# A change to a kernel

A Trainium2 kernel in raw Bass. Each change is traced through the code before it is run; then its result is given, and at the end why.

## The inputs

From the reference program:

~~~python
D_MODEL = 1024
BATCH = 1
SEQ = 512
DEPTH = 1
DEC_BATCH = 8
DEC_SEQ = 8
PAST_LEN = 4096
PAGE_SIZE = 128
GLA_HEADS = 4
GLA_DK = (D_MODEL // 2) // GLA_HEADS
GLA_DV = D_MODEL // GLA_HEADS
GLA_GATE_RANK = 16
GLA_TAU = 16.0
HGRN_EXPAND = 128
HGRN_HEADS = D_MODEL // HGRN_EXPAND
HGRN_DV = D_MODEL // HGRN_HEADS
LB_FLOOR = 1e-20
D_FF = ((8 * D_MODEL // 3 + 255) // 256) * 256
CHUNK = 64
EPS = 1e-6
SPLIT_SIZES = (
    GLA_HEADS * GLA_DK,
    GLA_HEADS * GLA_DK,
    GLA_HEADS * GLA_DV,
    GLA_HEADS * GLA_DV,
    GLA_GATE_RANK,
    HGRN_HEADS * HGRN_EXPAND,
    HGRN_HEADS * HGRN_EXPAND,
    HGRN_HEADS * HGRN_DV,
    HGRN_HEADS * HGRN_DV,
    D_MODEL,
    D_MODEL,
)
D_IN = sum(SPLIT_SIZES)
kernel_name = "gla_hgrn2_parallel_decoder_step"
_drawn_inputs = setup_inputs
def setup_inputs(seed: int = 0) -> dict:
    key = jax.random.key(seed)
    ks = jax.random.split(key, 16)
    f32 = jnp.float32
    nrm = lambda k, s, sc: jax.random.normal(k, s, f32) * sc
    gain = lambda k, s: 1.0 + 0.05 * jax.random.normal(k, s, f32)
    return {
        "x_prompt": nrm(ks[0], (BATCH, SEQ, D_MODEL), 1.0),
        "x_sample": nrm(ks[1], (DEC_BATCH, DEC_SEQ, D_MODEL), 1.0),
        "state_gla": nrm(ks[2], (DEPTH, DEC_BATCH, GLA_HEADS, GLA_DK, GLA_DV), 0.5),
        "state_hgrn": nrm(ks[3], (DEPTH, DEC_BATCH, HGRN_HEADS, HGRN_EXPAND, HGRN_DV), 0.5),
        "norm_mix_pre": gain(ks[4], (DEPTH, D_MODEL)),
        "norm_mix_post": gain(ks[5], (DEPTH, D_MODEL)),
        "norm_ffn_pre": gain(ks[6], (DEPTH, D_MODEL)),
        "norm_ffn_post": gain(ks[7], (DEPTH, D_MODEL)),
        "w_in": nrm(ks[8], (DEPTH, D_MODEL, D_IN), D_MODEL ** -0.5),
        "gla_w_lr2": nrm(ks[9], (DEPTH, GLA_GATE_RANK, GLA_HEADS * GLA_DK), GLA_GATE_RANK ** -0.5),
        "gla_b_lr": nrm(ks[10], (DEPTH, GLA_HEADS * GLA_DK), 0.1),
        "gla_onorm": gain(ks[11], (DEPTH, GLA_DV)),
        "hgrn_lb": nrm(ks[12], (DEPTH, HGRN_HEADS * HGRN_EXPAND), 0.5),
        "hgrn_onorm": gain(ks[13], (DEPTH, HGRN_DV)),
        "w_out": nrm(ks[14], (DEPTH, D_MODEL, D_MODEL), D_MODEL ** -0.5),
        "w_ffn_in": nrm(jax.random.fold_in(ks[15], 0), (DEPTH, D_MODEL, 2 * D_FF), D_MODEL ** -0.5),
        "w_ffn_out": nrm(jax.random.fold_in(ks[15], 1), (DEPTH, D_FF, D_MODEL), D_FF ** -0.5),
    }
def setup_inputs(seed=0):
    import zlib
    import numpy as np
    out = dict(_drawn_inputs(seed))
    spreads = {}
    factors = {}
    for name, (base, spread) in spreads.items():
        noise = np.random.default_rng([zlib.crc32(name.encode()), seed]).standard_normal(out[name].shape)
        drawn = base * np.exp(spread * noise) if base else spread * noise
        out[name] = __import__('jax').numpy.asarray(drawn.astype(out[name].dtype))
    for name, factor in factors.items():
        out[name] = (out[name] * factor).astype(out[name].dtype)
    return out
~~~

## The kernel

This version passes the check below. Parts that the changes do not touch are left out, as marked.

~~~python
from contextlib import ExitStack
import concourse.bass as bass
import concourse.mybir as mybir
ALU = mybir.AluOpType
ACT = mybir.ActivationFunctionType
F32 = mybir.dt.float32
F32R = mybir.dt.float32r
I32 = mybir.dt.int32
P = 128
D = 1024
KT = D // P
TP, NB, SL = 512, 8, 8
# ... lines 13 to 16 left out
NC = TP // C
# ... lines 18 to 91 left out
def build(nc, x_prompt, x_sample, state_gla, state_hgrn, norm_mix_pre, norm_mix_post, norm_ffn_pre,
# ... lines 93 to 97 left out
    def sem(name):
        return keep.enter_context(nc.semaphore(name))
# ... lines 100 to 110 left out
    ps = keep.enter_context(nc.psum_tensor("ps", [P, 8, 512], F32))
    def proj(u):
        return ps[:, 2 * (u % 2):2 * (u % 2) + 2, 0:HT]
    def out_bank(half, c):
        return ps[:, OUT_BANK[half][c], :]
    def slot(r):
        return ps[:, 4 + 2 * (r % 2):6 + 2 * (r % 2), :].rearrange("p a b -> p (a b)")
# ... lines 118 to 127 left out
    consts = sem("consts")
# ... lines 129 to 135 left out
    turned = sem("turned")
    x_hi_s = sem("x_hi_s")
# ... lines 138 to 202 left out
    A = lambda name, shape, dt=F32: sb(name, shape, dt, sa)
# ... lines 204 to 222 left out
    ones = A("ones", [P, P])
# ... lines 224 to 239 left out
    gain_rows = ps[:, 6:8, :].rearrange("p a b -> p (a b)")
    glr_out = ps[:, 4:6, 0:HT]
    def turned_x(c):
        return ps[:, 2 * (c % 3):2 * (c % 3) + 2, :].rearrange("p a b -> p (a b)").rearrange("p (k t) -> p k t", k=KT)[:, :, 0:tok(c)]
# ... lines 244 to 291 left out
    def _(sp):
# ... lines 293 to 312 left out
    def _(pool):
        n = 0
        for t in (ident, ones, mask, rowm):
            ins = nc.gpsimd.memset(t[:], 0.0 if t is ident else 1.0)
            ins.then_inc(consts, 1)
            n += 1
        pool.wait_ge(consts, n)
        nc.gpsimd.affine_select(out=ident[:], in_=ident[:], compare_op=ALU.not_equal, fill=1.0, base=0,
                                pattern=[[-1, P]], channel_multiplier=1).then_inc(consts, 1)
# ... lines 322 to 331 left out
        pool.wait_ge(consts, n)
        for i, L in enumerate(LEVELS):
            m = mask[:, i, :].rearrange("p (a r) -> p a r", r=L)
            nc.gpsimd.affine_select(out=m, in_=m, compare_op=ALU.is_ge, fill=0.0, base=0,
                                    pattern=[[-2 * L, C // 2 // L], [0, L]], channel_multiplier=1).then_inc(consts, 1)
            n += 1
            pool.wait_ge(consts, n)
            nc.gpsimd.affine_select(out=m, in_=m, compare_op=ALU.is_ge, fill=0.0, base=L - 1,
                                    pattern=[[2 * L, C // 2 // L], [0, L]], channel_multiplier=-1).then_inc(consts, 1)
            n += 1
        nc.gpsimd.affine_select(out=rowm[:], in_=rowm[:], compare_op=ALU.is_ge, fill=0.0, base=0,
                                pattern=[[-SL, NB]], channel_multiplier=1).then_inc(consts, 1)
        n += 1
        pool.wait_ge(consts, n)
        nc.gpsimd.affine_select(out=rowm[:], in_=rowm[:], compare_op=ALU.is_ge, fill=0.0, base=SL - 1,
                                pattern=[[SL, NB]], channel_multiplier=-1).then_inc(consts, 1)
        n += 1
        for t in (Am, As):
            nc.gpsimd.memset(t[:], 0.0).then_inc(consts, 1)
# ... lines 351 to 379 left out
    def _(act):
# ... lines 381 to 477 left out
        for j, n in SLOTS:
# ... lines 479 to 494 left out
            if j < G:
# ... lines 496 to 505 left out
                if n == 15:
                    turn_k(j)
                    if j == 0:
                        act.wait_ge(consts, CONSTS)
# ... lines 510 to 539 left out
    def _(dve):
# ... lines 541 to 548 left out
        dve.wait_ge(consts, 5)
# ... lines 550 to 675 left out
                        if c != 2:
                            dve.drain()
                        for h, (a, b) in enumerate(((0, 256), (256, 384), (384, 512))):
                            ins = dve.scalar_tensor_tensor(sp_t[:, c, a:b], sp_t[:, c - 1, a:b], dec[:, h, c:c + 1],
                                                           dS[:, a:b], ALU.mult, ALU.add)
                freed(ins, j, f"ds{i}")
                dve.drain().then_inc(sp_s, 1)
        def sample_states(j, i):
            s = step(j, f"ss{i}")
            h = (0, 0, 1, 2)[i]
            w = DVG if h == 0 else P
            for b, o in state_places(i):
                st = ssg[:, b, :] if h == 0 else ssh[:, b, h - 1, :]
                ins = dve.scalar_tensor_tensor(st, st, dec[:, h, NC + b:NC + b + 1],
                                               s[:, o:o + w], ALU.mult, ALU.add)
            freed(ins, j, f"ss{i}")
            dve.drain().then_inc(ss_s, 1)
        def early_lo(k):
            dve.wait_ge(m_hi, k + 1)
            dve.tensor_tensor(x_lo[:, k, :], merged[:, k, :], x_hi[:, k, :].bitcast(F32), ALU.subtract).then_inc(m_lo, 1)
        def gated(j, d):
            dve.wait_ge(o_sq, j * 4 + d + 2)
            dve.tensor_tensor(O[:, d:d + 2, :], O[:, d:d + 2, :], Gt[:, d:d + 2, :], ALU.mult)
            dve.drain()
        for j, n in SLOTS:
            if j < G:
                if 8 <= n < 8 + NL:
                    level_next(j, n - 8)
                dve.wait_ge(w_hi, j * NU + n + 4)
                split_lo(j * NU + n + 3)
                if n == 4:
                    log_decays(j)
                if n == 6:
                    block_decays(j)
                if n == 7:
                    if j == 0:
                        dve.wait_ge(consts, CONSTS)
                    diagonal(j)
                    dve.tensor_tensor(Q[:, :, :], Q[:, :, :], Z[:, :, :], ALU.mult).then_inc(lvl, 1)
                if 8 <= n < 8 + NL:
                    level_take(j, n - 8)
                if n == 7 + NL:
                    dve.drain().then_inc(a_s, 1)
                if n > GATE0 and (n - GATE0) % 2 == 0:
                    gate(j, (n - GATE0) // 2 - 1)
                if n == 16:
                    states(j)
            if j == G and n == 0:
                early_lo(0)
                early_lo(1)
            if j > 0:
                if n == 0:
                    gate(j - 1, 3)
                if n < 4:
                    sample_states(j - 1, n)
                if n == 2:
                    gated(j - 1, 0)
                if n == 3:
                    gated(j - 1, 2)
                if n == 4:
                    dve.wait_ge(rst, (j - 1) * 3 + 1)
                    dve.tensor_tensor(O[:, 0:2, :], O[:, 0:2, :], rs(j - 1, 0).rearrange("p (o t) -> p o t", o=1).broadcast_to([P, 2, T]), ALU.mult)
                if n == 5 and j == G:
                    for i in range(2):
                        dve.wait_ge(rst, (j - 1) * 3 + 2 + i)
                        dve.tensor_tensor(O[:, 2 + i, :], O[:, 2 + i, :], E2[:, i, :], ALU.mult)
                        dve.drain()
                        dve.tensor_tensor(merged[:, KT - 2 + i, :], O[:, i, :], O[:, 2 + i, :], ALU.add).then_inc(merged_s, 1)
                elif n == 5:
                    dve.wait_ge(rst, (j - 1) * 3 + 3)
                    dve.tensor_tensor(O[:, 2:4, :], O[:, 2:4, :], E2[:, :, :], ALU.mult)
                    dve.drain()
                    dve.tensor_tensor(merged[:, 2 * j - 2:2 * j, :], O[:, 0:2, :], O[:, 2:4, :], ALU.add).then_inc(merged_s, 1)
            if j == G and n == 0:
                early_lo(2)
                early_lo(3)
            if j == G and n == 1:
                early_lo(4)
                early_lo(5)
            if j == G and 1 <= n < 5:
# ... lines 756 to 766 stand in the diff
            if c >= 3:
                pe.wait_ge(x_lo_s, c - 2)
# ... lines 769 to 774 stand in the diff
            for k in range(KT):
                for x in (x_lo, x_hi):
                    m = nc.tensor.matmul(glr_out[:, q, :], w_hi_t[:, 0, k, :], x[:, k, q * HT:(q + 1) * HT],
                                         start=k == 0 and x is x_lo, stop=k == KT - 1 and x is x_hi)
        m.then_inc(unit_done, 1)
        def do_step(j, name):
            r = NO[j, name]
            s = slot(r)
            pe.wait_ge(step_free[r % 2], r // 2 + 1)
            if name == "decay":
                for q in range(2):
                    m = nc.tensor.matmul(s[:, q * 512:q * 512 + HT], wlr4[:, j * P:(j + 1) * P], glr[:, q * HT:(q + 1) * HT], start=True, stop=True)
            elif name[0] == "v":
                d = int(name[1:])
                pe.wait_ge(v_in, j * 4 + d + 1)
                for c in range(NT):
                    m = nc.tensor.transpose(s[0:tok(c), c * P:(c + 1) * P], Gt[:, d, c * P:c * P + tok(c)], ident[:, :])
            elif name == "diag":
                pe.wait_ge(qk_in, j + 1)
                for a in range(3 * NT):
                    c, h = divmod(a, 3)
                    for t in range(0, tok(c), STRIP):
                        cols = slice(c * C + t, c * C + t + STRIP)
                        m = nc.tensor.matmul(s[t:t + STRIP, a * STRIP:(a + 1) * STRIP], K[:, h, cols], Q[:, h, cols], start=True, stop=True)
            elif name[:5] == "level":
                i = int(name[5:])
                L = LEVELS[i]
                pe.wait_ge(lvl, j * NL + i + 1)
                for a in range(3 * NC):
                    c, h = divmod(a, 3)
                    o = a * C // 2
                    if L >= 32:
                        o, up = a // 2 * L, (a % 2) * L
                        for t in range(0, C, 2 * L):
                            for e in range(t, t + L, STRIP):
                                m = nc.tensor.matmul(s[up + e:up + e + STRIP, o:o + L], K[:, h, c * C + e:c * C + e + STRIP],
                                                     Q[:, h, c * C + t + L:c * C + t + 2 * L], start=True, stop=True)
                    else:
                        for t in range(0, C, STRIP):
                            m = nc.tensor.matmul(s[t:t + STRIP, o + t // 2:o + (t + STRIP) // 2], K[:, h, c * C + t:c * C + t + STRIP],
                                                 second(Q[:, h, c * C + t:c * C + t + STRIP], L), start=True, stop=True)
                if L <= 4:
                    for h in range(3):
                        o = 3 * NC * C // 2 + h * TS // 2
                        for t in range(0, TS, STRIP):
                            m = nc.tensor.matmul(s[t:t + STRIP, o + t // 2:o + (t + STRIP) // 2], K[:, h, TP + t:TP + t + STRIP],
                                                 second(Q[:, h, TP + t:TP + t + STRIP], L), start=True, stop=True)
            elif name[:2] == "kt":
                i = int(name[2:])
                if i == 0:
                    pe.wait_ge(qs, j + 1)
                for a in (range(8) if i == 0 else range(8, 3 * NT)):
                    c, h = divmod(a, 3)
                    m = nc.tensor.transpose(s[0:tok(c), (a % 8) * P:(a % 8 + 1) * P], K[:, h, c * P:c * P + tok(c)], ident[:, :])
            elif name[:2] == "ds":
                i = int(name[2:])
                pe.wait_ge(k_tok, j + 1)
                for c in (2 * i, 2 * i + 1):
                    for h, (a, b) in enumerate(((0, 256), (256, 384), (384, 512))):
                        o = (c % 2) * 512
                        m = nc.tensor.matmul(s[:, o + a:o + b], k_t[:, c, h * P:(h + 1) * P], v_t[:, c, a:b], start=True, stop=True)
            elif name[0] == "o":
                d = int(name[1:])
                h = head_of[d]
                cols = slice(d * P, (d + 1) * P)
                if d == 0:
                    pe.wait_ge(a_s, j + 1)
                    pe.wait_ge(sp_s, j * 2 + 2)
                    pe.wait_ge(st_in, j * 48 + 48)
                for c in range(NC):
                    m = nc.tensor.matmul(s[:, c * C:(c + 1) * C], v_t[:, c, cols], Am[:, 3 * c + h, :], start=True, stop=(c == 0))
                    if c > 0:
                        m = nc.tensor.matmul(s[:, c * C:(c + 1) * C], sp_t[:, c - 1, cols], Q[:, h, c * C:(c + 1) * C],
                                             start=False, stop=True)
                for b in range(NB):
                    st = ssg[:, b, cols] if d < 2 else ssh[:, b, d - 2, :]
                    for v in range(0, P, STRIP):
                        nc.tensor.matmul(s[v:v + STRIP, TP + b * SL:TP + (b + 1) * SL], st[:, v:v + STRIP], Q[:, h, TP + b * SL:TP + (b + 1) * SL],
                                         start=(b == 0), stop=False, skip_group_check=True)
                m = nc.tensor.matmul(s[:, TP:T], v_t[0:TS, NC, cols], As[:, h, :], start=False, stop=True, skip_group_check=True)
            elif name[:4] == "norm":
# ... lines 856 to 859 left out
                for a, b in ((0, TP), (TP, T)):
                    m = nc.tensor.matmul(s[:, a:b], ones[:, :], sqo(j, (0, 2, 3)[h])[:, a:b], start=True, stop=True)
# ... lines 862 to 923 left out
    def bank(i, m):
        return ps[:, SET[i % 2][BANK[m]], 0:HT]
# ... lines 926 to 929 left out
        before = mine[mine.index((i, g)) - 1]
# ... lines 931 to 999 left out
    def turned_tile(c):
        b = TURN_BANK[c]
        return ps[:, b:b + 2, :].rearrange("p a b -> p (a b)").rearrange("p (k t) -> p k t", k=KT)[:, :, 0:tok(c)]
    def f_bank(half, t):
        return ps[:, F_BANK[half, t], :]
    XM = TP - HT
    @block.sync
    def _(sp):
# ... lines 1008 to 1051 left out
    def _(pool):
# ... lines 1053 to 1062 left out
    def _(act):
# ... lines 1064 to 1214 left out
    def _(dve):
# ... lines 1216 to 1409 left out
    def _(pe):
# ... lines 1411 to 1547 left out
~~~

## The check

Each version is built for the chip and then run in the instruction-level simulator with its race detector on. The run must end, and the outputs must be finite and agree with the reference within bounds. A version can fail by a data race, a semaphore race, a deadlock, NaN or inf, wrong values, a read of memory that it has not written, or a refusal by the build. The simulator fills memory that was never written with NaN and refuses most reads of bytes that still belong to an earlier tile. The race detector takes semaphore waits and drains, with what follows from them, as order. Queue order serves between TensorE's matmuls and transposes, except in the row-tile case below; on another engine it does not order a compute instruction's write after an earlier compute instruction's read, whatever the distance. It also counts as data races, when nothing orders them, two engines on one PSUM bank and 32-partition quadrant, reads included; two matmuls from different row tiles of one tiling mode into one bank and quadrant; and two Pool instructions in which different Q7 cores both read or both write the same 16 partitions, the cores being counted from each operand's start partition. A wait on an engine's compute instruction covers its earlier compute instructions. Most reads of SBUF or PSUM bytes last written under another tensor's name are refused, padding included.

## Change 1, to the kernel above

~~~diff
--- before.py
+++ after.py
@@ -756,11 +756,17 @@
                 out_lo(dve, UB + 1 + n)
     @block.tensor
     def _(pe):
+        pe.wait_ge(consts, 2)
+        def keep_busy(n):
+            for _ in range(n):
+                nc.tensor.matmul(ps[:, 5, 0:P], ones[:, :], ones[:, :], start=True, stop=True)
+        keep_busy(6)
         pe.wait_ge(gain_diag, 1)
         pe.wait_ge(consts, 5)
         for k in range(2):
             m = nc.tensor.matmul(gain_rows[:, k * HALF:(k + 1) * HALF], ones[:, :], gains[:, 4 * k:4 * k + 4, :], start=True, stop=True)
         m.then_inc(gain_row, 1)
+        keep_busy(4)
         for c in range(NT):
             n = tok(c)
             pe.wait_ge(scaled, c + 1)
@@ -769,6 +775,8 @@
             for k in range(KT):
                 m = nc.tensor.transpose(turned_x(c)[:, k, :], xt[c][0:n, k * P:(k + 1) * P], ident[0:n, 0:n])
             m.then_inc(turned, 1)
+            if c < 2:
+                keep_busy(2)
         pe.wait_ge(w_lo, 2)
         for q in range(2):
             pe.wait_ge(x_lo_s, 3 if q == 0 else NT)
~~~

### Trace

1. Hunks, in order.
 - Hunk 1a: the PE block gains `pe.wait_ge(consts, 2)`, a helper `keep_busy(n)` that issues `n` matmuls from `ones` and `ones` into `ps[:, 5, 0:P]`, and a call `keep_busy(6)`.
 - Hunk 1b: `keep_busy(4)` after `m.then_inc(gain_row, 1)`.
 - Hunk 1c: `if c < 2: keep_busy(2)` after `m.then_inc(turned, 1)`.
 - Touched: PSUM bank 5 columns 0 to 127, SBUF `ones`, semaphore `consts`. Total added matmuls: 6 + 4 + 2 + 2 = 14. No buffer and no increment is added.

2. Who writes `ones`, and does value 2 cover it? Pool runs `for t in (ident, ones, mask, rowm)`, each memset followed by `ins.then_inc(consts, 1)`. The values are ident 1, ones 2, mask 3, rowm 4. Could the count reach 2 through ident and mask while `ones` is unfinished? The Trainium skill's GPSIMD page warns that Q7 cores run ahead individually, but it also says an instruction completes only when all eight cores are done. Each core handles its share of the instructions in order, so mask cannot complete on all cores before `ones` has. The detector also takes a wait on an engine's compute instruction as covering its earlier compute instructions. The second increment therefore belongs to `ones`.

3. Could another engine increment `consts` early? Every printed increment is on Pool, and Pool's own `pool.wait_ge(consts, n)` with n = 4 counts only its own memsets. Some Pool lines are left out, but the first four increments are printed in sequence. Later, `pe.wait_ge(consts, 5)` stays in place. The two PE waits rise, 2 then 5, and no clear is printed. Pool does not wait for PE in its printed lines before these increments, so the new wait closes no cycle.

4. Is `ones` rewritten while the fillers read it? The printed affine_selects target `ident`, `mask` and `rowm`; the later memsets target `Am` and `As`. `ones` is read by the gain_rows matmul and the norm matmuls as a constant. No printed write follows its memset.

5. Are the operands legal? `ones` is `[P, P]` F32 in SBUF: stationary 128 columns, moving 128 columns, K = 128. The output is 128 partitions by 128 fp32 = 512 bytes, inside one 2 KiB bank. Each matmul has `start=True, stop=True`, so it is a closed group and needs no earlier PSUM contents. The results are 128.0, finite.

6. Bank 5 against the gain rows. `gain_rows = ps[:, 6:8, :]` uses banks 6 and 7. `keep_busy(4)` follows `gain_row`'s increment, so a consumer may read banks 6 and 7 while bank 5 is written. The banks differ, so there is no collision. The increment is still on the last gain matmul: inside `keep_busy` the return value is discarded and `m` is not rebound.

7. Bank 5 against the turned tiles, from `2 * (c % 3)`:
 - c = 0: banks 0, 1; then two fillers in bank 5 while readers take 0, 1.
 - c = 1: banks 2, 3; then two fillers in bank 5 while readers may take 0 to 3.
 - c = 2: banks 4, 5, transposes k = 4 to 7 in bank 5. No filler follows, since `c < 2` is false.
 - c = 3: banks 0, 1; c = 4: banks 2, 3, with 64 tokens.
 Does a filler overwrite tile 2 before it is read? The last filler precedes tile 2's transposes. Fillers and transposes are both full-height TensorE work, and PSUM writes land in issue order by the PSUM page. Tile 2's reader waits on `turned` reaching 3, after every filler. Transposes with 128 tokens overwrite all 128 columns of k = 4.

8. Do leftover has_written bits disturb tile 2 or `glr_out` (banks 4, 5)? The fillers set bits on columns 0 to 127 of bank 5. `glr_out` begins its group with `start=k == 0 and x is x_lo`, which clears the bank's bits. The transposes are standalone writes, as tiles 3 and 4 are over tiles 0 and 1 in already written banks. Old sums are not added.

9. Does any other engine use bank 5 this early, for example as ACT or DVE scratch while the rows are scaled? Those ACT and DVE lines are left out, so this cannot be closed fully. The printed early views of bank 5 are `turned_x(2)`, `glr_out` and `slot(r)`, and all of them are first filled by PE after the fillers.

10. Python scope: `for _ in range(n)` is local to `keep_busy`; its `n` is a parameter, so `n = tok(c)` is untouched. `keep`, the ExitStack, is a different name.

11. Weighing: the riskiest access is the filler write into bank 5 beside the turned tiles. It is closed by `if c < 2` together with TensorE order before tile 2. The early read of `ones` is closed by the second Pool increment. What remains is an unseen scratch use of bank 5. The forecast is that the version passes.

Verdict before the run: it passes the check (chance of passing: 90 in 100).

### Result

The version passed the check. It also gave the right result on a Trainium2 chip.

## Why change 1 passed

A near version failed with a data race:

~~~text
PsumBankConflict: PSUM bank conflict (core 0): Activation READ(ps) and the earlier PE WRITE(ps) both use PSUM bank 5, partitions 0-31, and nothing orders them: the earlier instruction is PE instruction #52 and engine Activation is only synchronized with PE instructions through #40.
Prior Instruction I-2144 :  PE Matmult out=[dt.float32@ps_set+2560:[[4096, 128], [1, 128]]] in=[dt.float32@ones_set:[[128, 128], [1, 128]], dt.float32@ones_set:[[128, 128], [1, 128]]] start_tensor_calc=True stop_tensor_calc=True tile_size=(128, 128) tile_position=(0, 0) 
[cut]
~~~

From that version to this one:

~~~diff
--- before.py
+++ after.py
@@ -776,5 +776,5 @@
                 m = nc.tensor.transpose(turned_x(c)[:, k, :], xt[c][0:n, k * P:(k + 1) * P], ident[0:n, 0:n])
             m.then_inc(turned, 1)
-            if c < NC:
+            if c < 2:
                 keep_busy(2)
         pe.wait_ge(w_lo, 2)
~~~

The riskiest place is bank 5, where `keep_busy` writes `ps[:, 5, 0:P]`. `turned_x(c)` takes banks `2 * (c % 3)` and the next, so tiles 0, 1 and 2 sit in banks 0-1, 2-3 and 4-5. Tiles 3 and 4 return to 0-1 and 2-3. With `if c < 2` the last filler is issued before tile 2's transposes. The transposes follow it in TensorE order, so no filler comes between tile 2 and its readers.

The near version used `if c < NC`, which also put fillers after tile 2. Its message names a matmul of `ones` at `ps` + 2560, which is 5 * 512, bank 5 column 0, against an Activation read. Activation was synchronized only through PE #40. Counting matmuls and transposes alone, 6 + 2 + 4 + 8 + 2 + 8 + 2 + 8 = 40, so #40 is likely tile 2's last transpose, and #52 likely the second filler after tile 3. The message does not print the read; it is likely the evacuation of tile 2.

The deciding rule is in the message and the PSUM page: two engines on one bank and quadrant need an order, reads included. The other new dependence, on `ones`, holds because its memset carries the second `consts` increment.

The trace in hindsight. The forecast was right. Step 7 decided it: it listed the banks per tile and saw that the last filler precedes tile 2. Step 7's "Tile 2's reader waits on `turned` reaching 3" rests on a left-out wait; the near message, synchronized through #40, makes it likely. Its full 128-column overwrite rests on `tok` and `C`, also left out. Step 9 left open an unseen early use of bank 5 by another engine; the pass settles that for the checker, and the correct chip result agrees. Step 2's account of the second increment closes the early read of `ones`.

To carry over. When filler matmuls that nobody reads are added to keep TensorE busy, list which tile of the rotating PSUM views owns the filler's bank at each insertion point, and check that no other engine can still be reading that bank there.
